# A change to a kernel

A Trainium2 kernel in raw Bass. Each change is traced through the code before it is run; then its result is given, and at the end why.

## The inputs

From the reference program:

~~~python
D_MODEL = 1024
BATCH = 1
SEQ = 512
DEPTH = 1
DEC_BATCH = 1
DEC_SEQ = 512
PAST_LEN = 128
MIX_WIDTH = D_MODEL
MLA_WIDTH = MIX_WIDTH // 2
POOL_WIDTH = MIX_WIDTH - MLA_WIDTH
N_HEADS = 8
QK_NOPE_DIM = 64
QK_ROPE_DIM = 32
QK_HEAD_DIM = QK_NOPE_DIM + QK_ROPE_DIM
V_HEAD_DIM = MLA_WIDTH // N_HEADS
Q_LORA_RANK = D_MODEL // 4
KV_LORA_RANK = D_MODEL // 8
ROPE_THETA = 10000.0
Q_BLOCK = 128
POOL_WINDOWS = (2, 4, 8, 16)
N_POOL_GROUPS = len(POOL_WINDOWS)
POOL_GROUP_DIM = POOL_WIDTH // N_POOL_GROUPS
IN_WIDTH = Q_LORA_RANK + KV_LORA_RANK + QK_ROPE_DIM + POOL_WIDTH
D_FF = 2816
CONV_WIDTH = 3
PLE_DIM = 256
EPS = 1e-6
kernel_name = 'hybrid_mla_pool_encoder'
_drawn_inputs = setup_inputs
def setup_inputs(seed: int = 0) -> dict:
    key = jax.random.key(seed)
    ks = jax.random.split(key, 24)
    f32 = jnp.float32
    def nrm(k, shape, fan_in):
        return jax.random.normal(k, shape, f32) * (fan_in ** -0.5)
    def gain(k, shape):
        return 1.0 + 0.05 * jax.random.normal(k, shape, f32)
    L = DEPTH
    return {
        'x_prompt': jax.random.normal(ks[0], (BATCH, SEQ, D_MODEL), f32),
        'x_sample': jax.random.normal(ks[1], (DEC_BATCH, DEC_SEQ, D_MODEL), f32),
        'p_prompt': jax.random.normal(ks[2], (DEPTH, BATCH, SEQ, PLE_DIM), f32),
        'p_sample': jax.random.normal(ks[3], (DEPTH, DEC_BATCH, DEC_SEQ, PLE_DIM), f32),
        'norm1': gain(ks[4], (L, D_MODEL)),
        'w_in': nrm(ks[5], (L, D_MODEL, IN_WIDTH), D_MODEL),
        'q_a_norm': gain(ks[6], (L, Q_LORA_RANK)),
        'w_q_b': nrm(ks[7], (L, Q_LORA_RANK, N_HEADS, QK_HEAD_DIM), Q_LORA_RANK),
        'kv_a_norm': gain(ks[8], (L, KV_LORA_RANK)),
        'w_kv_b': nrm(ks[9], (L, KV_LORA_RANK, N_HEADS, QK_NOPE_DIM + V_HEAD_DIM), KV_LORA_RANK),
        'pool_w': nrm(ks[10], (L, N_POOL_GROUPS, POOL_GROUP_DIM, POOL_GROUP_DIM), POOL_GROUP_DIM),
        'pool_scale': gain(ks[11], (L, POOL_WIDTH)),
        'w_out': nrm(ks[12], (L, MIX_WIDTH, D_MODEL), MIX_WIDTH),
        'norm2': gain(ks[13], (L, D_MODEL)),
        'w_up': nrm(ks[14], (L, D_MODEL, 2 * D_FF), D_MODEL),
        'conv_w': nrm(ks[15], (L, CONV_WIDTH, 2 * D_FF), CONV_WIDTH),
        'conv_b': 0.02 * jax.random.normal(ks[16], (L, 2 * D_FF), f32),
        'w_down': nrm(ks[17], (L, D_FF, D_MODEL), D_FF),
        'norm3': gain(ks[18], (L, D_MODEL)),
        'w_ple_gate': nrm(ks[19], (L, D_MODEL, D_MODEL), D_MODEL),
        'b_ple_gate': 0.02 * jax.random.normal(ks[20], (L, D_MODEL), f32),
        'w_ple_proj': nrm(ks[21], (L, PLE_DIM, D_MODEL), PLE_DIM),
        'final_norm': gain(ks[22], (D_MODEL,)),
    }
def setup_inputs(seed=0):
    import zlib
    import numpy as np
    out = dict(_drawn_inputs(seed))
    spreads = {}
    factors = {'q_a_norm': 8.0,
     'kv_a_norm': 8.0,
     'conv_b': 18.047,
     'norm3': 200.0,
     'b_ple_gate': 200.0,
     'pool_scale': 8.0,
     'norm2': 6.879,
     'p_prompt': 2.794,
     'p_sample': 2.796,
     'w_ple_gate': 3.976,
     'w_ple_proj': 2.785}
    for name, (base, spread) in spreads.items():
        noise = np.random.default_rng([zlib.crc32(name.encode()), seed]).standard_normal(out[name].shape)
        drawn = base * np.exp(spread * noise) if base else spread * noise
        out[name] = __import__('jax').numpy.asarray(drawn.astype(out[name].dtype))
    for name, factor in factors.items():
        out[name] = (out[name] * factor).astype(out[name].dtype)
    return out
~~~

## The kernel

This version passes the check below. Parts that the changes do not touch are left out, as marked.

~~~python
from contextlib import ExitStack
import numpy as np
import concourse.bass as bass
from concourse import mybir
F32 = mybir.dt.float32
F32R = mybir.dt.float32r
ACT = mybir.ActivationFunctionType
ALU = mybir.AluOpType
AX_X = mybir.AxisListType.X
P = 128
D = 1024
S = 512
# ... lines 13 to 53 left out
UP_SLOT = {"1": 0, "6": 1, "5": 2, "2": 3, "7": 0, "3": 1, "4": 2}
# ... lines 55 to 58 left out
def encoder(nc, x, p_in, w, y, consts):
    with ExitStack() as ctx:
# ... lines 61 to 70 left out
        R = sb("R", [P, NSEQ, S])
# ... lines 72 to 118 left out
        def quarter(f, r):
            return RAW[f][:, r // 2, 4 * (r % 2):4 * (r % 2) + 4, :]
        def s1_buf(f):
            return (RB[:, :], R[:, 1, :])[f].rearrange("p (k m) -> p k m", k=4)
        S2 = R[:, 0, :].rearrange("p (k m) -> p k m", k=4)
        def entry_at(kind):
            return 3 if kind == "1" else 8 + ENTRY.index(kind)
        def up_at(kind, f):
            return 7 * f + STEADY.index(kind) + 1
        def done_at(kind, i, f, steady):
            return i * 14 + up_at(kind, f) if steady else entry_at(kind)
# ... lines 130 to 203 left out
        raw_in = [[sem(f"raw_in{f}{r}") for r in range(2)] for f in range(2)]
        ws_ready, uw_hi, uw_lo = sem("ws_ready"), sem("uw_hi"), sem("uw_lo")
        m_done, m_copied, m_summed = sem("m_done"), sem("m_copied"), sem("m_summed")
# ... lines 207 to 313 left out
        def _(sp):
# ... lines 315 to 365 left out
            def load_raw(i, f, r):
                cols = bass.ds(i * 2 * P + (f * P + (r // 2) * FF), P)
                sp.dma_start(quarter(f, r), w["w_up"][4 * P * (r % 2):4 * P * (r % 2 + 1), cols].rearrange("(k p) m -> p k m", p=P)).then_inc(raw_in[f][r % 2], 16)
            def load_first(r):
                sp.dma_start(RAWE[:, r // 2, 4 * (r % 2):4 * (r % 2) + 4, :], w["w_up"][4 * P * (r % 2):4 * P * (r % 2 + 1), (r // 2) * FF:(r // 2) * FF + P].rearrange(
                    "(k p) m -> p k m", p=P)).then_inc(raw_in[0][r % 2], 16)
# ... lines 372 to 437 left out
            def up_block(i, f, more=True, first=False):
                base = 7 * f
                if more:
                    sp.wait_ge(uw_lo, i * 14 + (base + UP_COUNT["7"]))
                    load_raw(i + 1, f, 0)
                    load_raw(i + 1, f, 2)
                    sp.wait_ge(uw_lo, i * 14 + (base + UP_COUNT["3"]))
                    load_raw(i + 1, f, 1)
                if f:
                    store_g(i, 0)
                else:
                    store_g(i - 1, 1)
                if more:
                    sp.wait_ge(uw_lo, i * 14 + (base + UP_COUNT["4"]))
                    load_raw(i + 1, f, 3)
                if f:
                    store_t(i - 1)
                else:
                    store_s(i - 1)
                    load_t(i - 1, first)
            up_block(1, 0, first=True)
            up_block(1, 1)
            with sp.Fori(2, NPAIR - 1) as i:
                up_block(i, 0)
                up_block(i, 1)
# ... lines 463 to 481 left out
            up_block(last, 0, more=False)
# ... lines 483 to 550 left out
        def _(pe):
# ... lines 552 to 847 left out
            def product(kind, f, k_slot, ks=range(4), fresh=False):
# ... lines 849 to 855 left out
                if ks[-1] == 3:
                    ins.then_inc(m_done, 1)
            def whole(c, ks=range(KT)):
# ... lines 859 to 865 left out
                if ks[-1] == KT - 1:
                    ins.then_inc(m_done, 4 if c == 3 else 1)
# ... lines 868 to 877 left out
            def up(i, f):
                base, before = 7 * f, 4 * f - 8
                for kind in STEADY:
# ... lines 881 to 893 left out
                    product(kind, f, UP_SLOT[kind])
# ... lines 895 to 1060 left out
        def _(act):
# ... lines 1062 to 1105 left out
            def diff_hi(q):
                g, s = 3 - q // 2, q % 2
                act.wait_ge(diff_ready[s], 4 - g)
                if q == 6:
                    act.wait_ge(acc_ready, 16)
                act.activation(diff_pair(q)[0], PD[:, s, g, :], ACT.Copy).then_inc(d_hi, 1)
# ... lines 1112 to 1133 left out
            diff_hi(0)
            diff_hi(1)
            act.wait_ge(poolw_in, 16)
            split_w_hi(act, T_POOL, acc_ready, 10, base=5)
            diff_hi(2)
            diff_hi(3)
            diff_hi(4)
            load_hi(7, acc_ready, 12)
            diff_hi(5)
# ... lines 1143 to 1165 left out
                for h in range(2):
                    act.activation(KH[0:NOPE, s, h, :], ps[bank][h * NOPE:(h + 1) * NOPE, :], ACT.Copy).then_inc(k_hi, 1)
            def q_split(i, j):
                s, h = divmod(j, 2)
                act.wait_ge(q_rot, i * 4 + j + 1)
                if i:
                    act.wait_ge(s_ready, i * 16 - 16 + 4 * (j + 1))
                act.activation(QH[0:HEAD, s, h, :], QF[0:HEAD, j % 2, :], ACT.Copy).then_inc(q_hi, 1)
            def values(i, s):
                act.wait_ge(v_proj, i * 2 + s + 1)
                if i >= 2:
                    act.wait_ge(o_ready, 2 * (i - 1))
                act.activation(VB[i % 2][:, s * TT:(s + 1) * TT, :],
                               ps[7 if i else 4 + s][:, :].rearrange("p (k d) -> p k d", k=TT), ACT.Copy).then_inc(v_copied, 1)
            def exponent(i, u):
                act.wait_ge(max_ready, i * 16 + u + 1)
                if i and u % 8 == 0:
                    act.wait_ge(rc_ready, i * 2 - 1 + u // 8)
                act.activation(p_buf(i * 16 + u), s_bank(i * 16 + u)[:, :], ACT.Exp,
                               bias=col[:, NB + u % 4:NB + u % 4 + 1],
                               accum_out=col[:, RS + u:RS + u + 1]).then_inc(exp_done, 1)
            def turned(i, u):
                j, t = divmod(u, TT)
                act.wait_ge(p_tr, i * 16 + u + 1)
                if i == 0 and u in (8, 12):
                    act.wait_ge(d_lo, 7 if u == 8 else 8)
                    act.wait_ge(keep_lo, 3 if u == 8 else 6)
                if t == 0 and i:
                    act.wait_ge(o_ready, 2 * (i - 1) + j // 2 + 1)
                act.activation(PT[:, (j + 2) % 4, :, t * P:(t + 1) * P],
                               ps[4 + u % 2][:, :].rearrange("p (k q) -> p k q", k=TT), ACT.Copy).then_inc(pt_ready, 1)
            def row_scale(i, s):
                act.wait_ge(rr_ready, i * 2 + s + 1)
                if i or s:
                    act.wait_ge(o_lo, i * 2 + s)
                act.activation(RB[:, :], ps[7][:, :], ACT.Copy).then_inc(rr_copied, 1)
            def output(i, s):
                act.wait_ge(o_norm, i * 2 + s + 1)
                act.activation(XH[:, s, i, :], RB[:, :], ACT.Copy).then_inc(o_hi, 1)
# ... lines 1205 to 1210 stand in the diff
                        exponent(i + 1, u + 2 - 4 * TT)
                    if i:
                        if u == 0:
                            k_split(i, 1)
                        if u == 1:
                            output(i - 1, 0)
                            values(i, 1)
                        if u == 4:
                            row_scale(i - 1, 1)
# ... lines 1220 to 1231 stand in the diff
                            split_w_hi(act, T_ATT, q_proj, 4, cols=4)
                        if u == 4:
                            q_split(0, 3)
                            act.wait_ge(v_proj, 2)
                            act.wait_ge(wkv_in, 32)
                            split_kv_hi(act, 1, k_proj, 2)
                        if u == 3:
                            keep(1)
                        if u == 5:
                            mix_out(6)
                            keep(3)
                        if u == 6:
                            mix_out(7)
                        if u == 7:
                            keep(5)
                        if u == 8:
                            q_split(1, 0)
                        if u == 9:
                            k_split(1, 0)
                            values(1, 0)
                        if u == 13:
                            row_scale(0, 0)
                    else:
                        if u == 2:
                            if last:
                                act.wait_ge(ring_in[slot(T_OUT)], 16)
                            else:
                                act.wait_ge(rot_done, i * 2 + 6)
                            split_w_hi(act, T_ATT, q_proj, i * 4 + 4, cols=KT if last else 4)
                        if u == 3:
                            q_split(i, 3)
                        if u == 4:
                            act.wait_ge(v_proj, i * 2 + 2)
                            if last:
                                act.wait_ge(ring_in[slot(T_OUT + 1)], 16)
                                split_w_hi(act, T_ATT + 1, k_proj, i * 2 + 2)
                            else:
                                act.wait_ge(wkv_in, i * 16 + 32)
                                split_kv_hi(act, i + 1, k_proj, i * 2 + 2)
                        if u == 7 and not last:
                            q_split(i + 1, 0)
                        if u == 8 and not last:
                            k_split(i + 1, 0)
                            values(i + 1, 0)
                        if u == 11:
                            row_scale(i, 0)
                    if not last:
                        if u == 13:
                            q_split(i + 1, 1)
                        if u == 15:
                            q_split(i + 1, 2)
                if last:
                    output(i, 0)
                    row_scale(i, 1)
                    output(i, 1)
            k_split(0, 0)
            q_split(0, 0)
            values(0, 0)
# ... lines 1290 to 1296 stand in the diff
            def ring_hi(n, more, free, count):
                act.wait_ge(ring_in[slot(n)], more * 8 + 16 * ((n - T_OUT) // 2 + 1))
                split_w_hi(act, n, free, count)
            def piece_hi(out, raw, free, count):
                act.wait_ge(free, count)
                act.activation(out, raw, ACT.Copy).then_inc(b_hi, 1)
            def up_hi(raw, free, count, slot_free, slot_count, k_slot):
                act.wait_ge(free, count)
                act.wait_ge(slot_free, slot_count)
                act.activation(up_w(WH, k_slot), raw, ACT.Copy).then_inc(uw_hi, 1)
            for m in range(KT):
                ring_hi(T_OUT + m + 2, 0, wo_ready, m + 1)
                if m == 3:
                    for a in range(4):
                        act.wait_ge(p_tr_ready, a + 1)
                        act.activation(PTS[:, a, :], ps[4 + a][:, :], ACT.Copy).then_inc(p_hi, 1)
            for m in range(KT - 2):
                ring_hi(T_OUT + KT + m + 2, 0, wo_ready, KT + m + 1)
                if m < 2:
                    for r in range(2):
                        act.wait_ge(raw_in[0][r], 32)
                    act.activation(EWH[:, m], RAWE[:, m], ACT.Copy).then_inc(uw_hi, 3 + m)
                if m >= 2:
                    for k in range(2 * m - 4, 2 * m - 2):
                        piece_hi(XH[:, 0, k, :], xt[:, XS[0], k, :], t_ready, k + 1)
            up_hi(quarter(1, 0), raw_in[1][0], 32, wo_ready, 2 * KT - 1, 0)
            up_hi(s1_buf(1), ws_ready, 2, wo_ready, 2 * KT - 1, 1)
            up_hi(S2, ws_ready, 6, wo_ready, 2 * KT, 2)
            act.wait_ge(x2_ready, 2 * KT)
            act.wait_ge(sq_sum, 2 * KT - 1)
            act.activation(SQT, xt[:, XS[1], KT - 1, :], ACT.Square).then_inc(x_sq, 1)
            up_hi(quarter(1, 1), raw_in[1][1], 32, wo_ready, 2 * KT, 3)
            def copy_m1(i, f, steady=True):
                act.wait_ge(m_done, done_at("1", i, f, steady))
                if steady:
                    act.wait_ge(m_summed, i * 6 + (3 * f - 3))
                act.activation(E1[:, f, :], ps[4 * f][:, :], ACT.Copy).then_inc(m_copied, 1 if steady else 2)
            def copy_m5(i, f, steady=True):
                act.wait_ge(m_done, done_at("5", i, f, steady))
                if steady:
                    act.wait_ge(m_summed, i * 6 + (3 * f - 3))
                act.activation(M5C[:, f, :], ps[4 * f + 2][:, :], ACT.Copy).then_inc(m_copied, 1 if steady else 2)
# ... lines 1339 to 1342 left out
            def gate0(i, f, steady=True, copied=False):
                act.wait_ge(cp_ready, i + 1)
                act.wait_ge(m_done, done_at("2", i, f, steady))
                if steady:
                    act.wait_ge(g_out[f], i * 16)
                    if copied:
                        act.wait_ge(s_sum, 1)
                    else:
                        act.wait_ge(s_sum, i * 4 - 1 + f)
                centre(SG[:, f, 0, :], 0, 0, f)
            def val1(i, f, steady=True):
                act.wait_ge(m_summed, sum_at(2, i, f, steady))
                act.wait_ge(g_ready, i * 4 + (2 * f - 1))
                centre(CV[:, 1, :], 3, 1, f)
            def gate1(i, f, steady=True):
                act.wait_ge(m_done, done_at("3", i, f, steady))
                centre(SG[:, f, 1, :], 2, 0, f)
            def val0(i, f, steady=True):
                act.wait_ge(m_done, done_at("4", i, f, steady))
                act.wait_ge(g_ready, i * 4 + 2 * f)
                centre(CV[:, 0, :], 1, 1, f)
            def silu(i, f, s):
                act.wait_ge(conv_done, i * 8 + (4 * f + 2 * s + 1))
                act.activation(SG[:, f, s, :], SG[:, f, s, :], ACT.Silu).then_inc(silu_done, 1)
            def whole_centre(c):
                out = (SG[:, 0, 0, :], CV[:, 1, :], SG[:, 0, 1, :], CV[:, 0, :])[c]
                bank, val = (0, 3, 2, 1)[c], c % 2
                act.wait_ge(m_done, WHOLE_DONE[bank])
# ... lines 1371 to 1373 left out
            for k in range(4):
                piece_hi(XH[:, 1, k, :], xt[:, XS[0], k, :], t_ready, 2 * KT + k + 1)
            copy_m1(0, 1, False)
            up_hi(quarter(1, 2), ws_ready, 4, m_done, entry_at("1"), 0)
            for k in range(4):
                piece_hi(MOVE["6"][0][:, k, :], xt[:, XS[0], k, :], t_ready, 2 * KT + 4 + k + 1)
            act.wait_ge(cp_ready, 1)
            whole_centre(0)
            act.wait_ge(m_done, WHOLE_DONE[3])
            for k in range(3):
                piece_hi(MOVE["7"][0][:, k, :], xt[:, XS[1], k, :], tp_ready, k + 1)
            copy_m5(0, 1, False)
            up_hi(s1_buf(0), ws_ready, 8, m_done, entry_at("5"), 1)
            piece_hi(MOVE["7"][0][:, 3, :], xt[:, XS[1], 3, :], tp_ready, 4)
            whole_centre(1)
            up_hi(quarter(1, 3), raw_in[1][1], 32, m_done, entry_at("6"), 2)
            for c in range(2, 4):
                whole_centre(c)
            for k in range(3):
                piece_hi(MOVE["4"][0][:, k, :], xt[:, XS[0], 4 + k, :], t4_ready, k + 1)
            silu(0, 0, 0)
            piece_hi(MOVE["4"][0][:, 3, :], xt[:, XS[0], 7, :], t4_ready, 4)
            up_hi(quarter(0, 1), raw_in[0][1], 64, m_done, entry_at("2"), 3)
            up_hi(quarter(0, 0), raw_in[0][0], 64, m_done, entry_at("7"), 0)
            gate0(0, 1, False)
            silu(0, 0, 1)
            up_hi(S2, ws_ready, 10, m_done, entry_at("3"), 1)
            up_hi(s1_buf(0), ws_ready, 9, m_done, entry_at("4"), 2)
            copy_m1(1, 0)
            val1(0, 1, False)
            gate1(0, 1, False)
            up_hi(quarter(0, 2), ws_ready, 11, m_done, 14 + up_at("1", 0), UP_SLOT["7"])
            silu(0, 1, 0)
            val0(0, 1, False)
            up_hi(quarter(0, 1), ws_ready, 12, m_done, 14 + up_at("6", 0), UP_SLOT["3"])
            copy_m5(1, 0)
            silu(0, 1, 1)
            up_hi(quarter(0, 3), raw_in[0][1], 64, m_done, 14 + up_at("5", 0), UP_SLOT["4"])
            up_hi(quarter(1, 1), raw_in[1][1], 64, m_done, 14 + up_at("2", 0), UP_SLOT["2"])
            gate0(1, 0, copied=True)
# ... lines 1414 to 1424 stand in the diff
                up_hi(quarter(f, 2), ws_ready, i * 8 + (4 * f + 3), m_done, i * 14 + up_at("1", f), UP_SLOT["7"])
                up_hi(quarter(f, 1), ws_ready, i * 8 + (4 * f + 4), m_done, i * 14 + up_at("6", f), UP_SLOT["3"])
                copy_m5(i, f)
                up_hi(quarter(f, 3), raw_in[f][1], i * 32 + 32, m_done, i * 14 + up_at("5", f), UP_SLOT["4"])
                gate0(i, f)
                if more:
                    up_hi(quarter(1 - f, 1), raw_in[1 - f][1], n * 32 + 32, m_done, i * 14 + up_at("2", f), UP_SLOT["2"])
                    up_hi(quarter(1 - f, 0), raw_in[1 - f][0], n * 32 + 32, m_done, i * 14 + up_at("7", f), UP_SLOT["1"])
                val1(i, f)
                gate1(i, f)
                if more:
                    up_hi(S2, ws_ready, i * 8 + (4 * f + 6), m_done, i * 14 + up_at("3", f), UP_SLOT["6"])
                silu(i, f, 0)
                val0(i, f)
# ... lines 1439 to 1445 stand in the diff
            last = NPAIR - 1
            up_block(last, 0)
            def down_w(n):
                act.wait_ge(wd_in[n % 4], 16 * (n // 4 + 2))
                if n < 4:
                    act.wait_ge(m_done, last * 14 + up_at("2734"[n], 1))
                else:
                    act.wait_ge(*unit_done(n - 4))
                act.activation(up_w(WH, d_slot(n)), up_w(WR, d_slot(n)), ACT.Copy).then_inc(w_hi, 1)
            def down_g(n):
                act.wait_ge(g_in[n % 4], 16 * (n // 4 + 2))
                if n < 4:
                    act.wait_ge(m_done, last * 14 + up_at("6", 1))
                else:
                    act.wait_ge(*unit_done(n - 4))
                act.activation(GH[:, n % 4, :], AR[:, n % 4, :], ACT.Copy).then_inc(g_hi, 1)
            copy_m1(last, 1)
            up_hi(quarter(1, 2), ws_ready, last * 8 + 7, m_done, last * 14 + up_at("1", 1), UP_SLOT["7"])
            up_hi(quarter(1, 1), ws_ready, last * 8 + 8, m_done, last * 14 + up_at("6", 1), UP_SLOT["3"])
            copy_m5(last, 1)
            up_hi(quarter(1, 3), raw_in[1][1], last * 32 + 32, m_done, last * 14 + up_at("5", 1), UP_SLOT["4"])
            gate0(last, 1)
            down_w(0)
            down_g(0)
            val1(last, 1)
            down_w(1)
            down_g(1)
            gate1(last, 1)
            down_w(2)
            down_g(2)
            silu(last, 1, 0)
            val0(last, 1)
            down_w(3)
            down_g(3)
            silu(last, 1, 1)
            def m1_copy(m):
                act.wait_ge(dn_ready, m + 1)
                act.activation(M1C[:, m, :], ps[m][:, :], ACT.Copy).then_inc(m_copied, 1)
            def x3_hi_of(j):
# ... lines 1485 to 1587 left out
        def _(dve):
# ... lines 1589 to 1708 left out
            split_w_lo(dve, 4, 4)
            dve.wait_ge(ss_ready, 1)
            mean(col[:, V_COL + 8:V_COL + 16], ps[6][:, 0:8], KV_RANK, v_ready)
            diagonal(B_KV, 2)
            pooled(3, 0, 1)
            chained = windows(dve, 2, 0, chained, True)
            pooled(3, 1, 1)
            split_w_lo(dve, 5, 5)
            diagonal(B_KV + 1, 2)
            pooled(4, 0, 2)
            chained = windows(dve, 1, 0, chained, True)
            pooled(4, 1, 2)
            split_w_lo(dve, T_POOL, T_POOL, base=5)
            for s in range(NSEQ):
                dve.wait_ge(rb_ready, B_KV + s + 1)
                apply(2, s, GKV, 4 + s)
            latent(5, 0, 0)
            latent(5, 0, 1)
            split_w_lo(dve, 7, 7)
            for s in range(NSEQ):
                latent_low(2, s, s + 1)
            latent(6, 1, 0)
            split_w_lo(dve, 8, 8)
            latent(6, 1, 1)
            split_w_lo(dve, T_ATT, T_ATT, cols=5)
            dve.wait_ge(ss_ready, 2)
            mean(col[:, V_COL + 16:V_COL + 20], ps[6][:, 0:4], Q_RANK, v_ready)
            split_kv_lo(dve, 0, T_ATT + 1)
            diagonal(B_Q, 3)
            dve.wait_ge(ss_ready, 3)
            mean(col[:, V_COL + 20:V_COL + 24], ps[6][:, 4:8], Q_RANK, v_ready)
            pooled(7, 0, 3)
            diagonal(B_Q + 1, 4)
            for c in range(2):
                apply(c, 0, GQ + c, 4)
            for c in range(2):
                latent_low(c, 0, 2 + c + 1)
            dve.wait_ge(rb_ready, B_Q + 2)
            for c in range(2):
# ... lines 1748 to 1754 stand in the diff
                    dve.wait_ge(q_lo, n - 1)
# ... lines 1756 to 1764 stand in the diff
                dve.tensor_tensor(QF[NOPE:HEAD, j % 2, :], QF[NOPE:HEAD, j % 2, :], QTMP[NOPE:HEAD, :],
                                  ALU.add).then_inc(q_rot, 1)
            def k_low(i, s):
                bank = 0 if i else (1, 6)[s]
                for h in range(2):
                    dve.wait_ge(k_hi, i * 4 + 2 * s + h + 1)
                    dve.tensor_tensor(KL[0:NOPE, s, h, :], ps[bank][h * NOPE:(h + 1) * NOPE, :], f32(KH[0:NOPE, s, h, :]),
                                      ALU.subtract).then_inc(k_lo, 1)
            def q_low(i, j):
                s, h = divmod(j, 2)
                dve.wait_ge(q_hi, i * 4 + j + 1)
                dve.tensor_tensor(QL[0:HEAD, s, h, :], QF[0:HEAD, j % 2, :], f32(QH[0:HEAD, s, h, :]),
                                  ALU.subtract).then_inc(q_lo, 1)
            def maximum(i, u):
                dve.wait_ge(s_ready, i * 16 + u + 1)
                dve.tensor_reduce(col[:, NB + u % 4:NB + u % 4 + 1], s_bank(i * 16 + u)[:, :], AX_X, ALU.max,
                                  negate=True).then_inc(max_ready, 1)
            def inverse(i, s):
                dve.wait_ge(exp_done, i * 16 + 8 * (s + 1))
                if i:
                    dve.wait_ge(dr_ready, i * 2 + s - 1)
                dve.reciprocal(col[:, RC + 8 * s:RC + 8 * s + 8], col[:, RS + 8 * s:RS + 8 * s + 8]).then_inc(rc_ready, 1)
            def scale_rows(i, s):
                dve.wait_ge(o_ready, i * 2 + s + 1)
                dve.wait_ge(rr_copied, i * 2 + s + 1)
                dve.tensor_tensor(RB[:, :], ps[6][:, :], RB[:, :], ALU.mult).then_inc(o_norm, 1)
            def output(i, s):
                dve.wait_ge(o_hi, i * 2 + s + 1)
                dve.tensor_tensor(XL[:, s, i, :], RB[:, :], f32(XH[:, s, i, :]), ALU.subtract).then_inc(o_lo, 1)
            def pair(i, last):
                for u in range(4 * TT):
                    if u + 2 < 4 * TT:
                        maximum(i, u + 2)
                    elif not last:
                        maximum(i + 1, u + 2 - 4 * TT)
                    if i:
                        if u == 0:
                            q_low(i, 2)
                        if u == 1:
# ... lines 1804 to 1810 left out
                    if i == 0:
                        if u == 0:
                            q_low(0, 1)
                        if u == 1:
                            rotate(0, 2)
# ... lines 1816 to 1818 left out
                        if u == 3:
                            q_low(0, 2)
                            rotate(0, 3)
# ... lines 1822 to 1829 left out
                        if u == 7:
                            rotate(1, 0)
# ... lines 1832 to 1834 left out
                            mix_low(7)
                        if u == 9:
                            q_low(1, 0)
                        if u == 10:
                            k_low(1, 0)
                    else:
                        if u == 2:
                            rotate(i, 3)
                        if u == 3:
                            split_w_lo(dve, T_ATT, i * 2 + (T_ATT + 2), cols=KT if last else 4)
                        if u == 4:
                            q_low(i, 3)
                        if u == 5:
                            if last:
                                split_w_lo(dve, T_ATT + 1, i * 2 + (T_ATT + 3))
                            else:
                                split_kv_lo(dve, i + 1, i * 2 + (T_ATT + 3))
                        if u == 7:
                            inverse(i, 0)
                        if u == 6 and not last:
                            rotate(i + 1, 0)
                        if u == 8 and not last:
                            k_low(i + 1, 0)
                        if u == 9 and not last:
                            q_low(i + 1, 0)
                    if u == 15:
                        scale_rows(i, 0)
                        inverse(i, 1)
                    if not last:
                        if u == 12:
                            rotate(i + 1, 1)
                        if u == 14:
                            q_low(i + 1, 1)
                            rotate(i + 1, 2)
                if last:
                    output(i, 0)
                    scale_rows(i, 1)
                    output(i, 1)
            rotate(0, 0)
            add_turned(0)
# ... lines 1875 to 1884 stand in the diff
                dve.wait_ge(wo_ready, s * KT + m + 1)
                dve.tensor_tensor(xt[:, XS[s], m, :], xt[:, XS[s], m, :], ps[m % 4][:, :], ALU.add).then_inc(x2_ready, 1)
            def norm_x2(s, m):
                dve.wait_ge(rb_ready, B_X2 + s + 1)
                piece = s * (1 + m // 4 + m // 7)
                dve.wait_ge(x2_out[piece], 16 if piece > 1 else 32)
                dve.scalar_tensor_tensor(xt[:, XS[s], m, :], xt[:, XS[s], m, :], par[:, N2 + m:N2 + m + 1], ps[4 + s][:, :],
                                         ALU.mult, ALU.mult).then_inc(t_ready, 1)
            def piece_lo(kind, k, raw):
                dve.wait_ge(b_hi, PIECE[kind] + k + 1)
                hi, lo = MOVE[kind]
                dve.tensor_tensor(lo[:, k, :], raw, f32(hi[:, k, :]), ALU.subtract).then_inc(b_lo, 1)
            def up_lo(raw, k_slot, count):
                dve.wait_ge(uw_hi, count)
                dve.tensor_tensor(up_w(WL, k_slot), raw, f32(up_w(WH, k_slot)), ALU.subtract).then_inc(uw_lo, 1)
            def norm2(s):
                dve.wait_ge(ss_ready, 4 + s)
                mean(col[:, V_COL + 24 + 4 * s:V_COL + 28 + 4 * s], ps[6][:, 4 * s:4 * s + 4], D, v_ready)
            for h in range(2):
                dve.wait_ge(xt_back[2 * XS[0] + h], 16)
            for m in range(KT):
                add_out(0, m)
                split_w_lo(dve, T_OUT + m + 2, T_OUT + m + 2)
            for h in range(2):
                dve.wait_ge(xt_back[2 * XS[1] + h], 16)
            for m in range(KT):
                add_out(1, m)
                if m < KT - 2:
                    split_w_lo(dve, T_OUT + KT + m + 2, T_OUT + KT + m + 2)
                if m == 0:
                    norm2(0)
                    diagonal(B_X2, 5)
                if m < 2:
                    dve.wait_ge(uw_hi, 3 + 4 * m)
                    dve.tensor_tensor(EWL[:, m], RAWE[:, m], f32(EWH[:, m]), ALU.subtract).then_inc(uw_lo, 3 + m)
                if 2 <= m < 6:
                    for k in range(2 * m - 4, 2 * m - 2):
                        norm_x2(0, k)
                    for k in range(2 * m - 4, 2 * m - 2):
                        piece_lo("12"[k // 4], k % 4, xt[:, XS[0], k, :])
                if m == 6:
                    up_lo(quarter(1, 0), 0, 8)
                    up_lo(s1_buf(1), 1, 9)
            up_lo(S2, 2, 10)
            norm2(1)
            diagonal(B_X2 + 1, 6)
            up_lo(quarter(1, 1), 3, 11)
# ... lines 1932 to 1962 left out
            def add_u2(i, f, steady=True):
                dve.wait_ge(m_done, done_at("6", i, f, steady))
# ... lines 1965 to 1970 left out
            def add_c22(i, f, steady=True):
                dve.wait_ge(m_done, done_at("7", i, f, steady))
# ... lines 1973 to 1985 left out
                out = (SG[:, f, 0], CV[:, 1], SG[:, f, 1], CV[:, 0])[c]
                dve.wait_ge(tap0, i * 8 + (4 * f + c + 1))
                dve.scalar_tensor_tensor(out[:, 0:S - 1], ps[4 * f + bank][:, 1:S], taps_of(2, val, f), out[:, 0:S - 1],
                                         ALU.mult, ALU.add).then_inc(conv_done, 1)
            def product(i, f, s):
                dve.wait_ge(silu_done, i * 4 + (2 * f + s + 1))
                dve.wait_ge(conv_done, i * 8 + (4 * f + (4, 2)[s]))
                dve.tensor_tensor(SG[:, f, s, :], SG[:, f, s, :], CV[:, s, :], ALU.mult).then_inc(g_ready, 1)
            for k in range(4):
                sum_t3(k)
                if k < 2:
                    piece_lo("6", 2 + k, xt[:, XS[0], 2 + k, :])
                else:
                    if k == 2:
                        up_lo(quarter(1, 2), 0, 12)
                    piece_lo("7", k - 2, xt[:, XS[1], k - 2, :])
            piece_lo("7", 2, xt[:, XS[1], 2, :])
            up_lo(s1_buf(0), 1, 13)
            piece_lo("7", 3, xt[:, XS[1], 3, :])
            add_u2(0, 1, False)
            add_v(0, 1, False)
            for c in range(2):
                tap_left(0, 0, c)
                tap_right(0, 0, c)
            up_lo(quarter(1, 3), 2, 14)
            add_c22(0, 1, False)
            for k in range(4):
                piece_lo("4", k, xt[:, XS[0], 4 + k, :])
            up_lo(quarter(0, 1), 3, 15)
            up_lo(quarter(0, 0), 0, 16)
            for c in range(2, 4):
                tap_left(0, 0, c)
                tap_right(0, 0, c)
            up_lo(S2, 1, 17)
            up_lo(s1_buf(0), 2, 18)
            product(0, 0, 1)
            product(0, 0, 0)
            def tap(i, f, c):
                tap_left(i, f, c)
# ... lines 2025 to 2035 stand in the diff
            add_c22(1, 0)
            up_lo(quarter(1, 0), UP_SLOT["1"], 23)
            product(0, 1, 1)
            up_lo(S2, UP_SLOT["6"], 24)
            product(0, 1, 0)
            tap(1, 0, 0)
            up_lo(s1_buf(1), UP_SLOT["5"], 25)
            for c in range(1, 4):
                tap(1, 0, c)
            def up_block(i, f, more=True, behind=False):
                base = 7 * f
                up_lo(quarter(f, 2), UP_SLOT["7"], i * 14 + (base + 5))
                add_u2(i, f)
                if not behind:
                    up_lo(quarter(f, 1), UP_SLOT["3"], i * 14 + (base + 6))
                add_v(i, f)
                if behind:
                    up_lo(quarter(f, 1), UP_SLOT["3"], i * 14 + (base + 6))
                up_lo(quarter(f, 3), UP_SLOT["4"], i * 14 + (base + 7))
                if more:
                    up_lo(quarter(1 - f, 1), UP_SLOT["2"], i * 14 + (base + 8))
                add_c22(i, f)
                if behind:
                    product(1, 0, 1)
                    product(1, 0, 0)
                tap_left(i, f, 0)
                if more:
                    up_lo(quarter(1 - f, 0), UP_SLOT["1"], i * 14 + (base + 9))
                tap_right(i, f, 0)
                tap_left(i, f, 1)
                if more:
                    up_lo(S2, UP_SLOT["6"], i * 14 + (base + 10))
                tap_right(i, f, 1)
                tap_left(i, f, 2)
                if more:
                    up_lo(s1_buf(1 - f), UP_SLOT["5"], i * 14 + (base + 11))
                tap_right(i, f, 2)
                tap_left(i, f, 3)
                product(i, f, 1)
                tap_right(i, f, 3)
                product(i, f, 0)
            up_block(1, 1, behind=True)
            with dve.Fori(2, NPAIR - 1) as i:
                up_block(i, 0)
                up_block(i, 1)
            last = NPAIR - 1
            up_block(last, 0)
# ... lines 2083 to 2088 left out
            up_lo(quarter(1, 2), UP_SLOT["7"], last * 14 + 12)
            add_u2(last, 1)
            up_lo(quarter(1, 1), UP_SLOT["3"], last * 14 + 13)
            add_v(last, 1)
            up_lo(quarter(1, 3), UP_SLOT["4"], last * 14 + 14)
# ... lines 2094 to 2259 left out
        def _(pool):
# ... lines 2261 to 2372 left out
            def combine(out, a, b, op, count, step=1):
                pool.tensor_tensor(out, a, b, op).then_inc(ws_ready, step)
                pool.wait_ge(ws_ready, count)
# ... lines 2376 to 2379 left out
            for r in range(2):
                pool.wait_ge(raw_in[1][r], 32)
            combine(s1_buf(1), quarter(1, 2), quarter(1, 3), ALU.add, 2, step=2)
            combine(quarter(1, 2), quarter(1, 0), quarter(1, 2), ALU.subtract, 4, step=2)
            combine(S2, s1_buf(1), quarter(1, 0), ALU.subtract, 6, step=2)
            combine(s1_buf(0), quarter(1, 1), S2, ALU.subtract, 8, step=2)
# ... lines 2386 to 2393 left out
            def up_sums(i, f, paired=False, late=0):
                n, base, wide = i * 8, 4 * f, 7 * f
                for r in range(2):
                    pool.wait_ge(raw_in[f][r], i * 32 + 32)
                pool.wait_ge(uw_lo, i * 14 + (wide - 8))
                combine(s1_buf(f), quarter(f, 2), quarter(f, 3), ALU.add, n + (base + 1))
                pool.wait_ge(uw_lo, i * 14 + (wide - 4))
                combine(S2, s1_buf(f), quarter(f, 0), ALU.subtract, n + (base + 2))
# ... lines 2402 to 2407 left out
                combine(quarter(f, 1), quarter(f, 1), S2, ALU.subtract, n + (base + 4))
# ... lines 2409 to 2527 left out
~~~

## The check

Each version is built for the chip and then run in the instruction-level simulator with its race detector on. The run must end, and the outputs must be finite and agree with the reference within bounds. A version can fail by a data race, a semaphore race, a deadlock, NaN or inf, wrong values, a read of memory that it has not written, or a refusal by the build. The simulator fills memory that was never written with NaN and refuses most reads of bytes that still belong to an earlier tile.

## Change 1, to the kernel above

~~~diff
--- before.py
+++ after.py
@@ -1205,6 +1205,8 @@
             def pair(i, last):
                 for u in range(4 * TT):
                     turned(i, u)
+                    if i == 0 and u == 0:
+                        q_split(0, 1)
                     if u + 2 < 4 * TT:
                         exponent(i, u + 2)
                     elif not last:
@@ -1220,12 +1222,11 @@
                         if u == 9:
                             output(i - 1, 1)
                     if i == 0:
-                        if u == 0:
-                            diff_hi(6)
                         if u == 1:
                             q_split(0, 2)
+                            diff_hi(6)
+                        if u == 2:
                             diff_hi(7)
-                        if u == 2:
                             keep(4)
                         if u == 3:
                             act.wait_ge(rot_done, 6)
@@ -1290,7 +1291,6 @@
             values(0, 1)
             k_split(0, 1)
             exponent(0, 0)
-            q_split(0, 1)
             exponent(0, 1)
             for i in range(HEADS // 2):
                 pair(i, i == HEADS // 2 - 1)
@@ -1414,11 +1414,26 @@
             up_hi(quarter(1, 0), raw_in[1][0], 64, m_done, 14 + up_at("7", 0), UP_SLOT["1"])
             up_hi(S2, ws_ready, 14, m_done, 14 + up_at("3", 0), UP_SLOT["6"])
             val1(1, 0)
+            up_hi(s1_buf(1), ws_ready, 13, m_done, 14 + up_at("4", 0), UP_SLOT["5"])
             gate1(1, 0)
             silu(1, 0, 0)
             val0(1, 0)
-            up_hi(s1_buf(1), ws_ready, 13, m_done, 14 + up_at("4", 0), UP_SLOT["5"])
+            copy_m1(1, 1)
+            up_hi(quarter(1, 2), ws_ready, 15, m_done, 14 + up_at("1", 1), UP_SLOT["7"])
             silu(1, 0, 1)
+            up_hi(quarter(1, 1), ws_ready, 16, m_done, 14 + up_at("6", 1), UP_SLOT["3"])
+            copy_m5(1, 1)
+            up_hi(quarter(1, 3), raw_in[1][1], 64, m_done, 14 + up_at("5", 1), UP_SLOT["4"])
+            gate0(1, 1)
+            up_hi(quarter(0, 1), raw_in[0][1], 96, m_done, 14 + up_at("2", 1), UP_SLOT["2"])
+            up_hi(quarter(0, 0), raw_in[0][0], 96, m_done, 14 + up_at("7", 1), UP_SLOT["1"])
+            val1(1, 1)
+            gate1(1, 1)
+            up_hi(S2, ws_ready, 22, m_done, 14 + up_at("3", 1), UP_SLOT["6"])
+            silu(1, 1, 0)
+            val0(1, 1)
+            up_hi(s1_buf(0), ws_ready, 21, m_done, 14 + up_at("4", 1), UP_SLOT["5"])
+            silu(1, 1, 1)
             def up_block(i, f, more=True):
                 n, raws = i + f, 4 * (1 - f)
                 copy_m1(i, f)
@@ -1439,7 +1454,6 @@
                 if more:
                     up_hi(s1_buf(1 - f), ws_ready, i * 8 + (4 * f + 5), m_done, i * 14 + up_at("4", f), UP_SLOT["5"])
                 silu(i, f, 1)
-            up_block(1, 1)
             with act.Fori(2, NPAIR - 1) as i:
                 up_block(i, 0)
                 up_block(i, 1)
@@ -1748,7 +1762,7 @@
                 apply(c, 1, GQ + c, 5)
             pooled(7, 1, 3)
             latent_low(0, 1, 5)
-            def rotate(i, j):
+            def rotate_cos(i, j):
                 n = i * 4 + j
                 dve.wait_ge(q_proj, n + 1)
                 if n >= 2:
@@ -1756,9 +1770,14 @@
                 else:
                     dve.wait_ge(acc_free, 16)
                 dve.tensor_tensor(QF[0:HEAD, j % 2, :], ps[0][0:HEAD, :], tab_q[0:HEAD, :], ALU.mult).then_inc(q_step, 1)
+            def rotate_sin(i, j):
+                n = i * 4 + j
                 if n:
                     dve.wait_ge(q_rot, n)
                 dve.tensor_tensor(QTMP[NOPE:HEAD, :], ps[0][HEAD:P, :], tab_q[HEAD:P, :], ALU.mult).then_inc(qf_ready, 1)
+            def rotate(i, j):
+                rotate_cos(i, j)
+                rotate_sin(i, j)
             def add_turned(j):
                 dve.wait_ge(q_step, j + 1)
                 dve.wait_ge(qf_ready, j + 1)
@@ -1875,10 +1894,11 @@
             k_low(0, 0)
             q_low(0, 0)
             latent_low(1, 1, 6)
+            rotate_cos(0, 1)
             maximum(0, 0)
-            rotate(0, 1)
+            maximum(0, 1)
+            rotate_sin(0, 1)
             add_turned(1)
-            maximum(0, 1)
             for i in range(HEADS // 2):
                 pair(i, i == HEADS // 2 - 1)
             def add_out(s, m):
@@ -2025,11 +2045,11 @@
                 tap_right(i, f, c)
             tap(0, 1, 0)
             up_lo(quarter(0, 2), UP_SLOT["7"], 19)
-            tap(0, 1, 1)
             add_u2(1, 0)
             add_v(1, 0)
+            tap(0, 1, 1)
+            up_lo(quarter(0, 1), UP_SLOT["3"], 20)
             tap(0, 1, 2)
-            up_lo(quarter(0, 1), UP_SLOT["3"], 20)
             tap(0, 1, 3)
             up_lo(quarter(0, 3), UP_SLOT["4"], 21)
             up_lo(quarter(1, 1), UP_SLOT["2"], 22)
~~~

### Trace

1. The diff, hunk by hunk.
 - ACT `pair`: `q_split(0, 1)` now runs after `turned(0, 0)` in pair 0; it touches QF slot 1, QH[s=0,h=1], `q_rot`, `q_hi`.
 - ACT `pair`, i == 0: `diff_hi(6)` moves from u=0 to u=1 after `q_split(0, 2)`; `diff_hi(7)` moves from u=1 to u=2, before `keep(4)`; `d_hi`, PD, `diff_ready`, `acc_ready`.
 - ACT before `pair`: the old `q_split(0, 1)` between the two `exponent` calls goes.
 - ACT up phase: `up_hi(s1_buf(1), ..., 13, ...)` moves ahead of `gate1(1, 0)`; `up_block(1, 1)` is unrolled in place, with `copy_m1(1, 1)` and `up_hi(quarter(1, 2), ...)` ahead of `silu(1, 0, 1)`.
 - ACT: the call `up_block(1, 1)` goes.
 - DVE: `rotate` splits into `rotate_cos` and `rotate_sin`.
 - DVE before `pair`: `rotate_cos(0, 1)`, both maxima, then `rotate_sin(0, 1)`, `add_turned(1)`.
 - DVE up phase: `add_u2(1, 0)`, `add_v(1, 0)` go ahead of `tap(0, 1, 1)`; `up_lo(quarter(0, 1), ..., 20)` goes ahead of `tap(0, 1, 2)`.

2. ACT order at the start of attention. New order: `k_split(0,0)`, `q_split(0,0)`, `values(0,0)`, (unprinted or printed) `values(0, 1)`, `k_split(0, 1)`, `exponent(0, 0)`, `exponent(0, 1)`, then `turned(0, 0)`, `q_split(0, 1)`, `exponent(0, 2)`. `turned(0,0)` waits `p_tr >= 1`, that is PE transposing the probabilities of unit 0. Does PE issue work that needs `q_hi` of head 1 before the transpose of unit 0? Units are u = j*TT + t with TT = 4, as `j, t = divmod(u, TT)` shows, so head 1 scores begin at u=4. The look-ahead is two units by `exponent(i, u + 2)` and `maximum(i, u + 2)`. At u=0 the scores for unit 2 are needed, head 0. So scores of head 1 come at about u=2, after `turned(0,0)`. PE also may project q heads; q projection j=2 goes to bank 0 after `qf_ready`, not after `q_hi`. The PE lines are left out, so the PE wait for `q_hi` cannot be placed exactly, but the printed distances leave a gap.

3. DVE order at the start. `rotate_cos(0, 1)`: n=1, waits `q_proj >= 2`; for n<2 waits `acc_free >= 16`. It was after `maximum(0, 0)`, and now before. `maximum(0, 0)` waits `s_ready >= 1`. Can `q_proj` reaching 2 depend on `maximum(0, 0)`? The second projection reuses bank 0, which needs `qf_ready` 1, done by `rotate(0, 0)` earlier. Scores of unit 0 need `q_lo` and `k_lo`, both issued on DVE before (`k_low(0, 0)`, `q_low(0, 0)`). PE may issue the projection after scores 0, 1, ... of head 0, since s_bank slots hold several units; previously `rotate(0, 1)` stood after `maximum(0, 0)` and before `maximum(0, 1)`, so PE reaching `q_proj` 2 needed at most `max_ready` 1. If PE waits there for `max_ready` 1 or for `exp_done` 1, the new order hangs.

4. Does PE place such a wait? `s_bank` alternates by its index; scores 0 and 1 fit two banks before any is released, and `maximum(0, 1)` came after `rotate(0, 1)`. The PE body is left out. The first release of a score bank is needed at unit 3, whose scores the pair loop's u=1 trip consumes. The second projection precedes `maximum(0, 1)` in the old program, since `rotate(0, 1)` completed before it. Nothing printed puts a wait on unit 0's maximum before projection 1. It stays unresolved in the unseen lines, with no evidence for a cycle.

5. `rotate_sin(0, 1)` waits `q_rot >= 1`, closed by `add_turned(0)`, which increments `q_rot`. It protects QTMP, read by `add_turned(0)`. `rotate_cos` writes QF slot 1, disjoint from slot 0 by `j % 2`. Semaphore order: `q_step` of n=1 rises before `qf_ready` of n=1, as before. `add_turned(1)` waits `q_step >= 2` and `qf_ready >= 2`; both increments stand ahead on DVE. Bank 0 is read by both; PE's next projection into it waits on something at or after the second read. `qf_ready` or `q_rot` moves later together, so the release stays behind the read. If PE released bank 0 on `q_rot`, `add_turned(1)` follows `rotate_sin`. Other calls of `rotate` run the same two halves back to back, and `n` is defined in each.

6. DVE `maximum(0, 1)` waits `s_ready >= 2` before `add_turned(1)`. Does the second score unit need `q_hi` 2? Head 0 covers units 0..3, so no. `max_ready` 2 then lets `exponent(0, 1)` run; NB columns 0 and 1 are distinct. `exponent(0,1)` no longer stands behind `q_split(0, 1)`, whose wait is `q_rot >= 2`. `p_buf` and its reuse concern units further on.

7. ACT `turned(0, 0)` then `q_split(0, 1)`, with DVE in `pair(0)`: u=0 runs `maximum(0, 2)`, then `q_low(0, 1)` waiting `q_hi >= 2`, then u=1 `maximum(0, 3)`, `rotate(0, 2)`. `q_hi` 2 needs `p_tr` 1, which needs `exp_done` 1, which needs `max_ready` 1: all earlier on DVE. `maximum(0, 2)` needs `s_ready` 3, and ACT's `exponent(0, 0)` and `(0, 1)` come ahead of `turned(0, 0)`. No cycle among printed lines.
 `rotate(0, 2)` overwrites QF slot 0 and waits `q_lo >= n - 1 = 1`, closed by `q_low(0, 0)`. `rotate(0, 3)` at u=3 waits `q_lo >= 2`, from `q_low(0, 1)`. `q_split(0, 1)` reads slot 1 and `q_low(0,1)` waits on it, so the overwrite is behind it.

8. `diff_hi(6)` at u=1: g = 0, s = 0; waits `diff_ready[0] >= 4` and `acc_ready >= 16`. `diff_hi(7)` at u=2: `diff_ready[1] >= 4`. Consumers use counts of `d_hi`. The order of increments is unchanged: 6 then 7. `turned(0, 8)` needs `d_lo >= 7` and `turned(0, 12)` needs `d_lo >= 8`; ACT's new places, u=1 and u=2, still precede u=8. Who lowers differences 6 and 7? The DVE lines around u=1 and u=2 (1816 to 1818, and 1804 to 1810) are left out.
 If DVE waits for `d_hi` 7 at u=0/u=1 ahead of `rotate(0, 2)`, ACT at u=1 has `q_split(0, 2)`, which waits `q_rot >= 3`, that is DVE's `rotate(0, 2)` and its `add_turned(2)`. Is there a cycle?

9. Printed DVE text at i == 0: u=0 has only `q_low(0, 1)`, u=1 starts with `rotate(0, 2)`, then three hidden lines, then u=3. The hidden lines 1816 to 1818 must hold `add_turned(2)` and perhaps one `if u == 2:` with a body. Nothing precedes `rotate(0, 2)` that waits for `d_hi`. With three hidden lines, `add_turned(2)` first is natural, since `add_turned(1)` follows `rotate_sin(0, 1)` everywhere. The old ACT order at u=1 was `q_split(0, 2)` then `diff_hi(7)`, so the old DVE could not wait for `d_hi` 8 ahead of `q_rot` 3; a wait for `d_hi` 7 ahead of it was possible only between `rotate(0, 2)` and `add_turned(2)`. In the two remaining lines an `if u == 2:` with its body is the likely content. ACT at u=2: `turned(0, 2)`, `exponent(0, 4)`, then `diff_hi(7)`.

10. Can `exponent(0, 4)` at ACT's u=2 depend on a DVE item behind `d_hi` 8? `exponent(0, 4)` waits `max_ready >= 5`, from DVE `maximum(0, 4)`, the first item of DVE's u=2. It precedes any difference at u=2. `turned(0, 2)` waits `p_tr` 3, from `exponent(0, 2)`. A DVE wait for `d_hi` 8 at u=2 after `maximum(0, 4)` is met, as is one in u=1 only if it does not precede `maximum(0, 4)`. If a hidden u=1 line waited for `d_hi` 8, then `maximum(0, 4)` would stand behind it, ACT would stop at `exponent(0, 4)`, and a hang would follow. The printed count leaves room for that, but it would have to be one of the three lines beside `add_turned(2)`. The deciding lines are left out. PE also may use the lows as fillers, only against `d_lo`.

11. PD's lifetime: `diff_hi` reads PD, and writes `diff_pair(q)[0]`. Reuse of PD by `turned` goes by `d_lo` and `keep_lo`: `act.wait_ge(d_lo, 7 if u == 8 else 8)` is the first of the two waits that guard PT slot (j+2)%4 = 0 at u=8 and 1 at u=12. Counts are unaffected.

12. ACT up phase. `uw_hi` order compared with the DVE counts: new ACT sequence after `gate0(1,0)`: quarter(1,0) [23], S2 [24], s1_buf(1) [25], quarter(1,2) [26], quarter(1,1) [27], quarter(1,3) [28], quarter(0,1) [29], quarter(0,0) [30], S2 [31], s1_buf(0) [32]. DVE `up_block(1, 1)`: base 7, i*14+12 = 26, 27, 28, 29, 30, 31, 32. They agree.
 `ws_ready` counts for i=1, f=1: i*8+4+3 = 15, 16, S2 8+4+6 = 18 by the template, yet the new line says 22; s1_buf template 8+4+5 = 17, yet 21.

13. Resolve that. The left-out template line for S2 reads `ws_ready, i * 8 + (4 * f + 6)`: i=1, f=1 gives 18. The s1 line reads `i * 8 + (4 * f + 5)`: 17. The passing first call (1, 0) uses 14 and 13, equal to 8+6 and 8+5. So 22 and 21 exceed the template by 4. What does Pool produce? `up_sums(i, f)` ends at n + base + 4: for (2, 0), the sums used by (1, 1), n = 16, base = 0: s1_buf(0) → 17, S2 → 18, quarter(0,2) → 19, quarter(0,1) → 20. The following `up_sums(2, 1)` gives 21 (s1_buf(1)) and 22 (S2).

14. Who lets Pool reach 21 and 22? `up_sums(2, 1)` waits `raw_in[1] >= 96` and `uw_lo >= 2*14 + (7 - 8) = 27` before combine 21, and `uw_lo >= 28 + 3 = 31` before combine 22 (S2). ACT's S2 at (1, 1) is `uw_hi` 31; DVE lowers it at `up_lo(S2, ..., i * 14 + (base + 10))` = 31, after waiting `uw_hi >= 31`. Thus `uw_lo` 31 comes only from the S2 low, which needs ACT's S2 high, which now waits `ws_ready >= 22`, which needs `uw_lo >= 31`. The number of `uw_lo` is aligned with `uw_hi`: the early `uw_hi` increments 3+4 and `uw_lo` 3+4 are equal, then one each.

15. Check the alignment: the `uw_hi` count that DVE waits for at the first `up_lo` is 8, following 7 by `EWH`, and `uw_lo` is incremented 3+m likewise. So after the low of `uw_hi` count c, `uw_lo` = c. The low of quarter(0,0), count 30, is the last before S2's; `uw_lo` stays at 30. Pool waits for 31. ACT waits for 22; DVE waits for `uw_hi` 31. A closed cycle on every schedule: Pool's `ws_ready` stops at 21.
 Could `ws_ready` reach 22 otherwise? The first sums use steps of 2 up to 8, then 1 each; the passing (1, 0) and (1, 1) counts 13..16 match, so no extra increments arise. The `paired` or `late` arguments concern lines 2402 to 2407, left out, and act after the S2 combine or between; with f=1 of pair 2 the wait on `uw_lo` 31 is printed and unconditional.

16. Remaining places. `copy_m1(1, 1)` ahead of `silu(1, 0, 1)` waits `m_done >= 14 + 8` and `m_summed >= 6`; DVE's `add_u2(1, 0)` was moved earlier, which helps. DVE's `up_lo(quarter(0,1))` at 20 precedes 21. E1[1] is its own slot. No further fault is needed there.

17. Weighing. The certain finding is the S2 copy at (1, 1): ACT waits `ws_ready >= 22`, where Pool's sum that makes 22 waits for `uw_lo` 31, which needs this very copy. Possible early attention cycles rest on unseen lines and are less likely. The forecast is a hang in the up projection.

Verdict before the run: it deadlocks (chance of passing: 4 in 100).

### Result

The version deadlocked.

~~~text
DeadlockException: Deadlock detected!
simulate(): machine quiescent with 12 timeline(s) still parked — deadlock:
  Core 0: DVE waits for ACT, ACT waits for PL, PL waits for DVE.
  The program has branches, so an instruction said to be still to come may never run.
  Core 0: DVE is stuck at I-8185 (TensorTensor, kernel.py:1919): uw_hi (Sem222) is 30 and must be >= 31. ACT I-6114 (Activation, kernel.py:1306) would add 1, but comes 1 instruction after I-6113, where ACT is stuck; 25 more instructions would add to it.
  Core 0: ACT is stuck at I-6113 (EventSemaphore, just before kernel.py:1306): ws_ready (Sem221) is 20 and must be >= 22. PL I-9597 (TensorTensor, kernel.py:2394) would add 1, but comes 11 instructions after I-9565, where PL is stuck; 11 more instructions would add to it.
  Core 0: PL is stuck at I-9565 (TensorCopy, kernel.py:2391): conv_done (Sem229) is 13 an
~~~

## Trying a fix

Steps 13 to 15 found the S2 slip: ACT waits `ws_ready` 22, DVE `uw_hi` 31. Pool parks earlier than traced, at `ws_ready` 20, `conv_done` 13 (target cut off). The template counts, 18 for S2 and 17 for the same slip at `s1_buf(0)`, must return.

~~~diff
--- before.py
+++ after.py
@@ -1430,8 +1430,8 @@
             val1(1, 1)
             gate1(1, 1)
-            up_hi(S2, ws_ready, 22, m_done, 14 + up_at("3", 1), UP_SLOT["6"])
+            up_hi(S2, ws_ready, 18, m_done, 14 + up_at("3", 1), UP_SLOT["6"])
             silu(1, 1, 0)
             val0(1, 1)
-            up_hi(s1_buf(0), ws_ready, 21, m_done, 14 + up_at("4", 1), UP_SLOT["5"])
+            up_hi(s1_buf(0), ws_ready, 17, m_done, 14 + up_at("4", 1), UP_SLOT["5"])
             silu(1, 1, 1)
             def up_block(i, f, more=True):
~~~

`ws_ready` stands at 20, so waits for 18 and 17 pass, `uw_hi` reaches 31 and DVE goes on to `tap_right`, which raises `conv_done` for Pool. The sums for (2, 0) bring `ws_ready` to 17 and 18, so both copies read finished data. Every other count in the unrolled block equals the template's. The run went through the new attention order without a report; a race further on remains a small risk. Chance of passing: 91 in 100.

The patched version passed the check.

The run confirms that 18 and 17 together let the kernel finish with values within bounds and no race report; no chip ran the patched version. It does not show what either line does alone, so the 17 rests on the code. The patch cures the fault: both waits again name the sums they read. It gives up no part of the change, and no other count of the unrolled block needs mending.

## Why change 1 failed

A copy's wait has to cover the sum it reads, and Pool must be able to reach the count it names without the copy. Here ACT waited for 22 ahead of the S2 copy, DVE waited for that copy's `uw_hi` 31, and Pool waited for a `conv_done` count that DVE raises only after that. Before the change, the call `up_block(1, 1)` computed the two counts: `i * 8 + (4 * f + 6)` and `i * 8 + (4 * f + 5)`. A chip would hang too: the Trainium skill, in Debugging Trainium Hangs, lists unsatisfiable semaphore waits as a cause.

The trace in hindsight. Steps 13 and 14 decided it: 22 against the template's 18, and a sum for 22 that needs the S2 copy first. Step 15 is false in "Pool's `ws_ready` stops at 21": it stops at 20, because Pool parks at a TensorCopy on `conv_done` before the sum that makes 21. Its "Pool waits for 31" is therefore false of this run too. The `uw_lo` cycle is real in the printed code but is not the one met. Steps 4 and 10 left doubts on unseen lines; the patched version keeps those attention edits and passes, so they do not hang. Step 13 is wrong to call the template's S2 line left out: it is printed in ACT's `up_block`.

To carry over. When a helper call is unrolled with literal counts, evaluate the helper's formula at its arguments for each wait and compare, then check that the producer can reach the count without the waiting instruction's own result.
